# A change to a kernel

A Trainium2 kernel in Tile. Each change is traced through the code before it is run; then its result is given, and at the end why.

## The inputs

From the reference program:

~~~python
D_MODEL = 1024
BATCH = 1
SEQ = 512
DEPTH = 1
HEAD_DIM = 64
FOX_HEADS = 8
FOX_WIDTH = FOX_HEADS * HEAD_DIM
DIFF_HEADS = 4
DIFF_QK_DIM = 64
DIFF_V_DIM = 2 * DIFF_QK_DIM
DIFF_WIDTH = DIFF_HEADS * DIFF_V_DIM
MIX_WIDTH = FOX_WIDTH + DIFF_WIDTH
D_FF = ((8 * D_MODEL + 767) // 768) * 256
BLOCK_Q = 128
EPS = 1e-6
NEG_INF = -1e30
SPLIT_SIZES = (
    FOX_WIDTH,
    FOX_WIDTH,
    FOX_WIDTH,
    FOX_HEADS,
    2 * DIFF_HEADS * DIFF_QK_DIM,
    2 * DIFF_HEADS * DIFF_QK_DIM,
    DIFF_WIDTH,
)
IN_WIDTH = sum(SPLIT_SIZES)
GRID_W = 64
NA_HEADS = 8
NA_HEAD_DIM = 64
D_ATTN = NA_HEADS * NA_HEAD_DIM
NA_KH = 8
NA_KW = 16
Q_BLOCK_W = 16
K_BLOCK_W = 2 * NA_KW
N_COL_BLOCKS = GRID_W // Q_BLOCK_W
CONV_CH = 512
CONV_K = 31
D_FF_2 = 2816
FFN_CONV_K = 3
D_IN = 3 * D_ATTN + 2 * CONV_CH + 2 * D_MODEL
NEG = -1e30
_drawn_inputs = setup_inputs
def setup_inputs(seed=0):
    out = dict(first_inputs(seed))
    for name, value in second_inputs(seed + 1).items():
        if name != "x":
            out[name + "_2"] = value
    return out
def setup_inputs(seed=0):
    import zlib
    import numpy as np
    out = dict(_drawn_inputs(seed))
    spreads = {}
    factors = {'lambda_k1': 2.77,
     'lambda_q2': 2.911,
     'diff_norm_g': 4.305,
     'ffn_norm_g': 3.79,
     'b_in_2': 7.908,
     'rpb_2': 7.176,
     'conv_dw_b_2': 8.0,
     'conv_ln_g_2': 2.676,
     'conv_ln_b_2': 21.683,
     'ffn_dw_b_2': 7.623}
    for name, (base, spread) in spreads.items():
        noise = np.random.default_rng([zlib.crc32(name.encode()), seed]).standard_normal(out[name].shape)
        drawn = base * np.exp(spread * noise) if base else spread * noise
        out[name] = __import__('jax').numpy.asarray(drawn.astype(out[name].dtype))
    for name, factor in factors.items():
        out[name] = (out[name] * factor).astype(out[name].dtype)
    return out
~~~

## The kernel

This version passes the check below.

~~~python
import math
from contextlib import ExitStack
import numpy as np
import concourse.bacc as bacc
import concourse.bass as bass
import concourse.tile as tile
from concourse import mybir
from concourse.bass_utils import run_bass_kernel_spmd as _run
F32 = mybir.dt.float32
F32R = mybir.dt.float32r
BF16 = mybir.dt.bfloat16
I32 = mybir.dt.int32
AF = mybir.ActivationFunctionType
ALU = mybir.AluOpType
PSUM = bass.MemoryType.PSUM
DRAM = bass.MemoryType.DRAM
P = 128
T = 512
D = 1024
KD = D // P
FF = 2816
KF = FF // P
EPS = 1e-6
NEG = -(2.0 ** 100)
LAM_INIT = 0.8 - 0.6 * math.exp(-0.3 * 0)
CONV_K = 31
CONV_B = 4
_VEC = {}
_n = 0
for _name, _cols in (
    ("gffn", 8), ("gfin", 8), ("n1", 8), ("n2", 8), ("nf", 8), ("bin", 32),
    ("cw", 4 * CONV_K), ("cb", 4), ("lg", 4), ("lb", 4), ("fw", 44 * 3), ("fb", 44),
    ("dg", 1), ("bf", 1),
):
    _VEC[_name] = (_n, _cols)
    _n += _cols
NVEC = _n
C_ID, C_MASK, C_DIST, NCST = 0, 128, 256, 768
def body(tc, A, out):
    nc = tc.nc
    act, dve, pool, pe = nc.scalar, nc.vector, nc.gpsimd, nc.tensor
    ctx = ExitStack()
    con = ctx.enter_context(tc.tile_pool(name="con", bufs=1))
    wp = ctx.enter_context(tc.tile_pool(name="wp", bufs=3))
    sm = ctx.enter_context(tc.tile_pool(name="sm", bufs=2))
    ps = ctx.enter_context(tc.tile_pool(name="ps", bufs=4, space=PSUM))
    dr = ctx.enter_context(tc.tile_pool(name="dr", bufs=2, space=DRAM))
    def bank(tag, name, cols=512):
        return ps.tile([P, 512], F32, tag=tag, name=name)[:, :cols]
    def copy_hi(dst, src, scale=1.0):
        act.activation(dst, src, AF.Copy, scale=scale)
    nload = [0]
    def wload(src, n, shape):
        raw = wp.tile([P, 1024], F32, tag="raw", name="w_raw", bufs=2)[:, :n]
        hi = wp.tile([P, 1024], F32R, tag="whi", name="w_hi")[:, :n]
        lo = wp.tile([P, 1024], F32R, tag="wlo", name="w_lo")[:, :n]
        nc.sync.dma_start(raw, src)
        copy_hi(hi, raw)
        dve.tensor_tensor(lo, raw, hi.bitcast(F32), ALU.subtract)
        nload[0] += 1
        a, b = shape
        return (hi.rearrange("p (a b) -> p a b", a=a), lo.rearrange("p (a b) -> p a b", a=a))
    def mm3(dst, wh, wl, xh, xl, first, last):
        pe.matmul(dst, wh, xh, start=first, stop=False)
        pe.matmul(dst, wh, xl, start=False, stop=False)
        pe.matmul(dst, wl, xh, start=False, stop=last)
    def rsqrt(z, n, name):
        y = sm.tile([P, 16], F32, tag="rs_y", name=f"y_{name}", bufs=6)[:, :n]
        a = sm.tile([P, 16], F32, tag="rs_a", name=f"a_{name}")[:, :n]
        dve.tensor_scalar(y.bitcast(I32), z.bitcast(I32), -0.5, float(0x5F3759DF), ALU.mult, ALU.add)
        for _ in range(3):
            dve.tensor_tensor(a, y, y, ALU.mult)
            dve.scalar_tensor_tensor(a, a, -0.5, z, ALU.mult, ALU.mult)
            dve.scalar_tensor_tensor(y, a, 1.5, y, ALU.add, ALU.mult)
        return y
    def bcast(col, name, tag="rb"):
        d = dr.tile([T], F32, tag="bc", name=f"d_{name}", bufs=4)
        b = sm.tile([P, T], F32, tag=tag, name=f"b_{name}", bufs=1 if tag == "rb" else 2)
        nc.sync.dma_start(d.rearrange("(b p) -> p b", p=P), col)
        nc.sync.dma_start(b, d.partition_broadcast(P))
        return b, d
    cst = con.tile([P, NCST], F32, name="cst")
    vec = con.tile([P, NVEC], F32, name="vec")
    xres = con.tile([P, KD + 1, T], F32, name="xres")
    at0 = [0]
    def X(k):
        return xres[:, (at0[0] + k) % 9, :]
    xh = con.tile([P, KD, T], F32R, name="xh")
    xl = con.tile([P, KD, T], F32R, name="xl")
    ident = cst[:, C_ID:C_ID + P]
    idb = con.tile([P, P], BF16, name="idb")
    maskb = con.tile([P, P], BF16, name="maskb")
    ones = con.tile([P, 1], F32, name="ones")
    def V(name, k=0, n=1):
        o = _VEC[name][0]
        return vec[:, o + k:o + k + n]
    g1 = con.tile([P, KD], F32, name="g1")
    nc.sync.dma_start(g1, A["g1"])
    dve.memset(ones, 1.0)
    tmp = ctx.enter_context(tc.tile_pool(name="tmp", bufs=2))
    class Stats:
        def __init__(self, name):
            self.name = name
            self.acc = None
        def add(self, src, scale=1.0):
            if self.acc is None:
                self.acc = tmp.tile([P, T], F32, tag="acc", name=f"acc_{self.name}")
                act.activation(self.acc, src, AF.Square, scale=scale)
                return
            sq = tmp.tile([P, T], F32, tag="sq", name=f"sq_{self.name}")
            act.activation(sq, src, AF.Square, scale=scale)
            pool.tensor_tensor(self.acc, self.acc, sq, ALU.add)
        def column(self, mul=1.0 / D, eps=EPS):
            t = bank("B", f"st_{self.name}", 4)
            for b in range(4):
                pe.matmul(t[:, b:b + 1], self.acc[:, b * P:(b + 1) * P], ones, start=True, stop=True)
            z = sm.tile([P, 4], F32, tag="z", name=f"z_{self.name}", bufs=4)
            dve.tensor_scalar(z, t, mul, eps, ALU.mult, ALU.add)
            return z
    def split(k, g):
        copy_hi(xh[:, k, :], X(k), g)
        dve.scalar_tensor_tensor(xl[:, k, :], X(k), g, xh[:, k, :].bitcast(F32), ALU.mult, ALU.subtract)
    def group_kouter(w, g, banks):
        n = len(banks)
        kk = 8 // n
        for kp in range(KD // kk):
            wh, wl = wload(w[g, kp], 1024, (kk, n * P))
            for q in range(kk):
                k = kp * kk + q
                for j, t in enumerate(banks):
                    c = slice(j * P, (j + 1) * P)
                    mm3(t, wh[:, q, c], wl[:, q, c], xh[:, k, :], xl[:, k, :], k == 0, k == KD - 1)
    def group_tokens(w, banks, before=None, after=None):
        for kp in range(KD // 2):
            if before:
                before(kp)
            wh, wl = wload(w[kp], 1024, (2, 512))
            for q in range(2):
                k = kp * 2 + q
                for b, t in enumerate(banks):
                    th, tl = xh[:, k, b * P:(b + 1) * P], xl[:, k, b * P:(b + 1) * P]
                    pe.matmul(t, th, wh[:, q, :], start=k == 0, stop=False)
                    pe.matmul(t, th, wl[:, q, :], start=False, stop=False)
                    pe.matmul(t, tl, wh[:, q, :], start=False, stop=k == KD - 1)
            if after:
                after(kp)
    def block_inner(w, m, kn, oh, ol, t, per=8):
        for k0 in range(0, kn, per):
            n = min(per, kn - k0)
            wh, wl = wload(w[m, :, k0 * P:(k0 + n) * P], n * P, (n, P))
            for q in range(n):
                k = k0 + q
                mm3(t, wh[:, q, :], wl[:, q, :], oh[:, k, :], ol[:, k, :], k == 0, k == kn - 1)
    def qk_split(pair, S, K, qsrc, ksrc, bq=None, bk=None):
        for c in (0, 1):
            r = slice(64 * c, 64 * c + 64)
            o = slice(64 - 64 * c, 128 - 64 * c)
            if bq is None:
                copy_hi(S[c][r, 0, :], qsrc[r])
                pool.tensor_tensor(S[c][r, 1, :], qsrc[r], S[c][r, 0, :].bitcast(F32), ALU.subtract)
                copy_hi(K[c][r, :], ksrc[r])
                dve.tensor_tensor(K[c][o, :], ksrc[r], K[c][r, :].bitcast(F32), ALU.subtract)
            else:
                act.activation(S[c][r, 0, :], qsrc[r], AF.Identity, bias=bq[r])
                dve.scalar_tensor_tensor(S[c][r, 1, :], qsrc[r], bq[r], S[c][r, 0, :].bitcast(F32), ALU.add, ALU.subtract)
                act.activation(K[c][r, :], ksrc[r], AF.Identity, bias=bk[r])
                dve.scalar_tensor_tensor(K[c][o, :], ksrc[r], bk[r], K[c][r, :].bitcast(F32), ALU.add, ALU.subtract)
            nc.sync.dma_start(S[c][o, :, :].bitcast(F32), S[c][r, :, :].bitcast(F32))
    a1 = ExitStack()
    ap = a1.enter_context(tc.tile_pool(name="a1", bufs=1))
    at = a1.enter_context(tc.tile_pool(name="a1t", bufs=2))
    mix = ap.tile([P, KD, T], F32, name="mix")
    st = Stats("n1")
    def load_x(kp):
        for k in (2 * kp, 2 * kp + 1):
            nc.sync.dma_start(X(k), A["x"][k * P:(k + 1) * P, :])
            split(k, g1[:, k:k + 1])
    def stat_x(kp):
        for k in (2 * kp, 2 * kp + 1):
            st.add(X(k))
    vb = [bank("A", f"fv{b}") for b in range(4)]
    group_tokens(A["w_fv"], vb, load_x, stat_x)
    wfr = ap.tile([P, KD, 8], F32, name="wfr")
    wfl = at.tile([P, KD, 64], F32R, name="wfl", tag="bc")
    nc.sync.dma_start(vec, A["vec"])
    nc.sync.dma_start(wfr, A["w_flog"])
    nc.sync.dma_start(cst, A["cst"])
    pool.memset(wfl.bitcast(F32), 0.0)
    copy_hi(wfl[:, :, 0:8], wfr)
    dve.tensor_tensor(wfl[:, :, 32:40], wfr, wfl[:, :, 0:8].bitcast(F32), ALU.subtract)
    r1 = rsqrt(st.column(), 4, "n1")
    rb, _ = bcast(r1, "n1")
    fl = bank("B", "flog")
    pe.matmul(fl[0:64, :], wfl[:, 0, :], xh[:, 0, :], start=True, stop=False)
    for k in range(KD):
        pe.matmul(fl[0:8, :], wfl[:, k, 0:8], xl[:, k, :], start=False, stop=False)
        if k:
            pe.matmul(fl[0:64, :], wfl[:, k, :], xh[:, k, :], start=False, stop=k == KD - 1)
    fvh = ap.tile([P, 4, 4, 192], F32R, name="fvh", tag="vh")
    fvl = ap.tile([P, 4, 4, 192], F32R, name="fvl", tag="vl")
    for t in (fvh, fvl):
        pool.memset(t[:, :, :, 64:128].bitcast(F32), 0.0)
    def v_evac(t, b, vh, vl, col):
        for c in (0, 1):
            s = t.rearrange("p (q c d) -> p q c d", q=4, c=2)[:, :, c, :]
            o = slice(128 * c, 128 * c + 64)
            copy_hi(vh[:, b, :, o], s, col)
            dve.scalar_tensor_tensor(vl[:, b, :, o], s, col, vh[:, b, :, o].bitcast(F32), ALU.mult, ALU.subtract)
    for b in range(4):
        v_evac(vb[b], b, fvh, fvl, r1[:, b:b + 1])
    act.activation(idb, ident, AF.Copy)
    act.activation(maskb, cst[:, C_MASK:C_MASK + P], AF.Copy)
    def row(name):
        return at.tile([8, T], F32, tag="pe", name=name, bufs=4)
    fz = row("fz")
    act.activation(fz, fl[32:40, :], AF.Copy)
    dve.tensor_tensor(fz, fl[0:8, :], fz, ALU.add)
    dve.tensor_tensor(fz, fz, rb[0:8, :], ALU.mult)
    fa, fm = row("fa"), row("fm")
    act.activation(fa, fz, AF.Abs, bias=V("bf")[0:8])
    dve.tensor_scalar(fm, fz, V("bf")[0:8], 0.0, ALU.add, ALU.min)
    act.activation(fa, fa, AF.Exp, scale=-1.0)
    act.activation(fa, fa, AF.Ln, bias=ones[0:8])
    dve.tensor_tensor(fm, fm, fa, ALU.subtract)
    cur = fm
    for s in range(9):
        d = 1 << s
        nxt = row(f"cs{s}")
        pool.tensor_copy(nxt[:, 0:d], cur[:, 0:d])
        dve.tensor_tensor(nxt[:, d:], cur[:, d:], cur[:, :T - d], ALU.add)
        cur = nxt
    nxt = row("c8")
    dve.tensor_scalar(nxt, cur, -8.0, None, ALU.mult)
    cd = dr.tile([8, T], F32, name="cd", bufs=1)
    nc.sync.dma_start(cd, nxt)
    pt_slots = []
    for i in range(2):
        h = ap.tile([P, 11, P], F32R, name=f"pth{i}")
        l = ap.tile([P, 11, P], F32R, name=f"ptl{i}")
        pool.memset(h[:, 0, :].bitcast(F32), 0.0)
        pool.memset(l[:, 0, :].bitcast(F32), 0.0)
        pt_slots.append((h, l))
    npt = [0]
    def transposed(pt):
        h, l = pt_slots[npt[0] % 2]
        npt[0] += 1
        for o, items in ((1, [(0, 0), (1, 0), (2, 0), (3, 0)]), (5, [(1, 1), (2, 1), (3, 1), (3, 3)]), (9, [(2, 2), (3, 2)])):
            t = bank("B", "ptr")
            n = len(items) * P
            for x, (i, j) in enumerate(items):
                pe.transpose(t[:, x * P:(x + 1) * P], pt[i][:, j * P:(j + 1) * P], ident)
            ho = h[:, o:o + len(items), :].rearrange("p a b -> p (a b)")
            lo = l[:, o:o + len(items), :].rearrange("p a b -> p (a b)")
            copy_hi(ho, t[:, :n])
            dve.tensor_tensor(lo, t[:, :n], ho.bitcast(F32), ALU.subtract)
        return h, l
    PV = ((0, slice(1, 5), 0), (1, slice(5, 8), 128), (2, slice(9, 11), 256), (3, slice(0, 9, 8), 256))
    def values(dst, vh, vl, h, l, first, last):
        for j, s, t0 in PV:
            o = dst[:, t0:].rearrange("p (a b) -> p a b", b=P)
            pe.matmul(o, vh(j), h[:, s, :], start=first and j == 0, stop=False)
            pe.matmul(o, vh(j), l[:, s, :], start=False, stop=False)
            pe.matmul(o, vl(j), h[:, s, :], start=False, stop=last and j == 3)
    def softmax_block(t, n, bias, p, rs):
        nm = sm.tile([P, 1], F32, tag="nm", name="nm", bufs=6)
        dve.tensor_tensor_reduce(p[:, :n], t[:, :n], bias, -0.125, 3.0e38, ALU.add, ALU.min, nm)
        act.activation(p[:, :n], p[:, :n], AF.Exp, bias=nm, scale=-1.0, accum_out=rs)
    def qk_proj(w, p, name, tag="A"):
        qb, kb = bank(tag, f"{name}q{p}"), bank(tag, f"{name}k{p}")
        group_kouter(w, p, (qb, kb))
        qf = at.tile([P, T], F32, tag="qf", name=f"{name}qf{p}", bufs=1)
        kf = at.tile([P, T], F32, tag="kf", name=f"{name}kf{p}", bufs=1)
        dve.tensor_tensor(qf, qb, rb, ALU.mult)
        dve.tensor_tensor(kf, kb, rb, ALU.mult)
        S = [at.tile([P, 2, T], F32R, tag="S", name=f"{name}S{p}{c}", bufs=3) for c in (0, 1)]
        K = [at.tile([P, T], F32R, tag="K", name=f"{name}K{p}{c}", bufs=3) for c in (0, 1)]
        qk_split(p, S, K, qf, kf)
        return S, K
    def causal_scores(S, K, i, mask):
        t = bank("B", "sc")
        n = max(256, (i + 1) * P)
        q = slice(i * P, (i + 1) * P)
        pe.matmul(t[:, :n], S[:, 0, q], K[:, :n], start=True, stop=False)
        pe.matmul(t[:, :n], S[:, 1, q], K[:, :n], start=False, stop=not mask)
        if mask:
            pe.matmul(t[:, q], idb, maskb, start=False, stop=True)
        return t
    def fox(p, S, K):
        o = bank("B", f"fo{p}")
        for c in (0, 1):
            h = 2 * p + c
            bc = at.tile([P, T], F32, tag="bc", name=f"bc{h}")
            nc.sync.dma_start(bc, cd[h, :].partition_broadcast(P))
            pt = []
            rs = sm.tile([P, 4], F32, tag="rsum", name=f"rs{h}", bufs=3)
            for i in range(4):
                t = causal_scores(S[c], K[c], i, True)
                e = at.tile([P, T], F32, tag="pe", name=f"p{h}{i}", bufs=4)
                softmax_block(t, (i + 1) * P, bc[:, :(i + 1) * P], e, rs[:, i:i + 1])
                pt.append(e)
            rr = sm.tile([P, 4], F32, tag="rrec", name=f"rr{h}", bufs=3)
            dve.reciprocal(rr, rs)
            for i in range(4):
                n = (i + 1) * P
                dve.tensor_scalar(pt[i][:, :n], pt[i][:, :n], rr[:, i:i + 1], None, ALU.mult)
            th, tl = transposed(pt)
            v = slice(64 * c, 64 * c + 128)
            values(o, lambda j: fvh[:, j, p, v], lambda j: fvl[:, j, p, v], th, tl, c == 0, c == 1)
        act.activation(mix[:, p, :], o, AF.Copy)
    for p in range(4):
        S, K = qk_proj(A["w_fqk"], p, "f", "A" if p else "B")
        fox(p, S, K)
    lam = sm.tile([P, 2], F32, tag="lam", name="lam", bufs=1)
    lt = sm.tile([P, 64], F32, tag="lt", name="lt", bufs=1)
    lv = sm.tile([P, 4, 64], F32, tag="lv", name="lv", bufs=1)
    nc.sync.dma_start(lv.rearrange("p a b -> p (a b)"), A["lam"].partition_broadcast(P))
    for i in (0, 1):
        a, b = lv[:, 2 * i], lv[:, 2 * i + 1]
        dve.tensor_tensor(lt, a, b, ALU.mult)
        dve.tensor_reduce(lam[:, i:i + 1], lt, mybir.AxisListType.X, ALU.add)
    act.activation(lam, lam, AF.Exp)
    nlam = sm.tile([P, 1], F32, tag="nlam", name="nlam", bufs=1)
    dve.tensor_tensor(nlam, lam[:, 1:2], lam[:, 0:1], ALU.subtract)
    dve.tensor_scalar(nlam, nlam, -LAM_INIT, None, ALU.add)
    dg2 = sm.tile([P, 1], F32, tag="dg2", name="dg2", bufs=1)
    dve.tensor_scalar(dg2, V("dg"), 1.0 - LAM_INIT, None, ALU.mult)
    dq0 = qk_proj(A["w_dqk"], 0, "d")
    db = [bank("A", f"dv{b}") for b in range(4)]
    group_tokens(A["w_dv"], db)
    dvh = ap.tile([P, 4, 4, P], F32R, name="dvh", tag="vh")
    dvl = ap.tile([P, 4, 4, P], F32R, name="dvl", tag="vl")
    for b in range(4):
        t = db[b].rearrange("p (h d) -> p h d", h=4)
        copy_hi(dvh[:, b], t, r1[:, b:b + 1])
        dve.scalar_tensor_tensor(dvl[:, b], t, r1[:, b:b + 1], dvh[:, b].bitcast(F32), ALU.mult, ALU.subtract)
    def diff(h, S, K):
        slope = 2.0 ** (-8.0 * (h + 1) / 4)
        bias = at.tile([P, T], F32, tag="bc", name=f"ab{h}")
        dve.tensor_scalar(bias, cst[:, C_DIST:C_DIST + T], -8.0 * slope, None, ALU.mult)
        dve.tensor_tensor(bias[:, T - P:], bias[:, T - P:], cst[:, C_MASK:C_MASK + P], ALU.add)
        rs = sm.tile([P, 2, 4], F32, tag="drs", name=f"drs{h}")
        pt = []
        for i in range(4):
            n = (i + 1) * P
            es = []
            for c in (0, 1):
                t = causal_scores(S[c], K[c], i, False)
                e = at.tile([P, T], F32, tag="pe" if c == 0 else "pe2", name=f"d{h}{i}{c}", bufs=4 if c == 0 else 2)
                softmax_block(t, n, bias[:, T - n:], e, rs[:, c, i:i + 1])
                es.append(e)
            m = sm.tile([P, 1], F32, tag="dm", name=f"dm{h}{i}", bufs=3)
            dve.reciprocal(m, rs[:, 1, i:i + 1])
            dve.scalar_tensor_tensor(m, m, nlam, rs[:, 0, i:i + 1], ALU.mult, ALU.mult)
            dve.scalar_tensor_tensor(es[0][:, :n], es[1][:, :n], m, es[0][:, :n], ALU.mult, ALU.add)
            pt.append(es[0])
        th, tl = transposed(pt)
        o = bank("B", f"do{h}")
        values(o, lambda j: dvh[:, j, h, :], lambda j: dvl[:, j, h, :], th, tl, True, True)
        sq = tmp.tile([P, T], F32, tag="sq", name=f"dsq{h}")
        act.activation(sq, o, AF.Square)
        ov = mix[:, 4 + h, :]
        act.activation(ov, o, AF.Copy)
        t = bank("B", f"dss{h}", 4)
        for b in range(4):
            pe.matmul(t[:, b:b + 1], sq[:, b * P:(b + 1) * P], ones, start=True, stop=True)
        e2 = sm.tile([P, 4], F32, tag="e2", name=f"e2{h}")
        dve.scalar_tensor_tensor(e2, rs[:, 0, :], EPS, rs[:, 0, :], ALU.mult, ALU.mult)
        z = sm.tile([P, 4], F32, tag="z", name=f"dz{h}", bufs=4)
        dve.scalar_tensor_tensor(z, t, 1.0 / P, e2, ALU.mult, ALU.add)
        y = rsqrt(z, 4, f"d{h}")
        yb, _ = bcast(y, f"d{h}", tag="drb")
        dve.scalar_tensor_tensor(ov, ov, dg2, yb, ALU.mult, ALU.mult)
    nxt_sk = dq0
    for h in range(4):
        cur_sk = nxt_sk
        if h < 3:
            nxt_sk = qk_proj(A["w_dqk"], h + 1, "d")
        diff(h, *cur_sk)
    for k in range(KD):
        copy_hi(xh[:, k, :], mix[:, k, :])
        dve.tensor_tensor(xl[:, k, :], mix[:, k, :], xh[:, k, :].bitcast(F32), ALU.subtract)
    def residual(m, t):
        dve.tensor_tensor(X(m), t, X(m), ALU.add)
    def rows_cols(t):
        return t.rearrange("p (r g c) -> p r g c", g=4, c=16)
    def cols_rows(t):
        return t.rearrange("p (g r c) -> p r g c", g=4, c=16)
    st = Stats("ffn")
    ob = [bank("A", f"wo{m}") for m in range(4)]
    group_kouter(A["w_out_a"], 0, ob)
    done = []
    for m in range(4):
        residual(m, ob[m])
        st.add(X(m))
    for m in range(4, 8):
        t = bank("B", f"wo{m}")
        block_inner(A["w_out_b"], m - 4, KD, xh, xl, t)
        residual(m, t)
        st.add(X(m))
    a1.close()
    for m in range(8):
        split(m, V("gffn", m))
    def ffn_pools():
        f = ExitStack()
        fp = f.enter_context(tc.tile_pool(name="ff", bufs=1))
        ft = f.enter_context(tc.tile_pool(name="fft", bufs=2))
        hh = fp.tile([P, KF, T], F32R, name="hh")
        hl = fp.tile([P, KF, T], F32R, name="hl")
        return f, ft, hh, hl
    f1, ft, hh, hl = ffn_pools()
    r = None
    for g in range(KF // 2):
        bk = [bank("AB"[g % 2], f"g{g}{j}") for j in range(4)]
        group_kouter(A["w_gu"], g, bk)
        if r is None:
            r = rsqrt(st.column(), 4, "ffn")
            rb, _ = bcast(r, "ffn")
        for j in (0, 1):
            k = 2 * g + j
            gt = ft.tile([P, T], F32, tag="gt", name=f"gt{k}")
            ut = ft.tile([P, T], F32, tag="ut", name=f"ut{k}")
            dve.tensor_tensor(gt, bk[j], rb, ALU.mult)
            act.activation(gt, gt, AF.Silu)
            dve.tensor_tensor(ut, bk[2 + j], gt, ALU.mult)
            pool.tensor_tensor(ut, ut, rb, ALU.mult)
            copy_hi(hh[:, k, :], ut)
            pool.tensor_tensor(hl[:, k, :], ut, hh[:, k, :].bitcast(F32), ALU.subtract)
    gg = sm.tile([P, 8], F32, tag="gg", name="gg", bufs=1)
    dve.tensor_tensor(gg, V("gfin", 0, 8), V("n1", 0, 8), ALU.mult)
    st, st2 = Stats("fin"), Stats("n1b")
    for m in range(8):
        t = bank("AB"[(m // 4) % 2], f"wd{m}")
        block_inner(A["w_down"], m, KF, hh, hl, t)
        at0[0] = 0
        old = X(m)
        at0[0] = 8
        dve.tensor_tensor(cols_rows(X(m)), rows_cols(t), rows_cols(old), ALU.add)
        st.add(X(m))
        st2.add(X(m), V("gfin", m))
        split(m, gg[:, m:m + 1])
    f1.close()
    b2 = ExitStack()
    bp = b2.enter_context(tc.tile_pool(name="b2", bufs=1))
    n2 = ExitStack()
    np_ = n2.enter_context(tc.tile_pool(name="na", bufs=1))
    at = n2.enter_context(tc.tile_pool(name="nat", bufs=2))
    u = bp.tile([P, CONV_B, T], F32, name="u")
    cu = bp.tile([P, CONV_B, T], F32, name="cu")
    seen = np_.tile([P, 2, 256], F32, name="seen")
    nc.sync.dma_start(seen.rearrange("p a b -> p (a b)"), A["seen"])
    bv = np_.tile([P, 512], F32, name="bv")
    nc.sync.dma_start(bv, A["bv"].partition_broadcast(P))
    f2 = f2b = None
    for p in range(4):
        ca, cb = bank("A", f"ca{p}"), bank("A", f"cb{p}")
        group_kouter(A["w_cab"], p, (ca, cb))
        if f2 is None:
            zf = st.column()
            ra = rsqrt(zf, 4, "fin")
            z2 = st2.column(eps=0.0)
            dve.tensor_tensor(z2, z2, ra, ALU.mult)
            dve.tensor_tensor(z2, z2, ra, ALU.mult)
            dve.tensor_scalar(z2, z2, EPS, None, ALU.add)
            rn = rsqrt(z2, 4, "n1b")
            f2 = sm.tile([P, 4], F32, tag="f2", name="f2", bufs=1)
            dve.tensor_tensor(f2, rn, ra, ALU.mult)
            f2b, _ = bcast(f2, "f2")
            rab, _ = bcast(ra, "ra", tag="drb")
        ta = at.tile([P, T], F32, tag="qf", name=f"ta{p}", bufs=1)
        tb = at.tile([P, T], F32, tag="kf", name=f"tb{p}", bufs=1)
        dve.tensor_tensor(rows_cols(ta), cols_rows(ca), cols_rows(f2b), ALU.mult)
        dve.tensor_tensor(rows_cols(tb), cols_rows(cb), cols_rows(f2b), ALU.mult)
        act.activation(tb, tb, AF.Sigmoid, bias=V("bin", 12 + p))
        dve.scalar_tensor_tensor(u[:, p, :], ta, V("bin", 8 + p), tb, ALU.add, ALU.mult)
    taps = [(p, j) for p in range(CONV_B) for j in range(CONV_K) if j != 15]
    def drip(n):
        for p, j in taps[:n]:
            s = j - 15
            o = slice(max(0, -s), T - max(0, s))
            i = slice(max(0, s), T - max(0, -s))
            dve.scalar_tensor_tensor(cu[:, p, o], u[:, p, i], V("cw", p * CONV_K + j), cu[:, p, o], ALU.mult, ALU.add)
        del taps[:n]
    for p in range(CONV_B):
        dve.tensor_scalar(cu[:, p, :], u[:, p, :], V("cw", p * CONV_K + 15), V("cb", p), ALU.mult, ALU.add)
    vb = [bank("A", f"nv{g}") for g in range(4)]
    group_tokens(A["w_nv"], vb)
    nvh = bp.tile([P, 4, 4, 192], F32R, name="nvh", tag="vh")
    nvl = bp.tile([P, 4, 4, 192], F32R, name="nvl", tag="vl")
    for t in (nvh, nvl):
        pool.memset(t[:, :, :, 64:128].bitcast(F32), 0.0)
    for g in range(4):
        vf = at.tile([P, T], F32, tag="qf", name=f"vf{g}", bufs=1)
        dve.scalar_tensor_tensor(vf, vb[g], f2[:, g:g + 1], bv, ALU.mult, ALU.add)
        for c in (0, 1):
            s = vf.rearrange("p (q c d) -> p q c d", q=4, c=2)[:, :, c, :]
            o = slice(128 * c, 128 * c + 64)
            copy_hi(nvh[:, g, :, o], s)
            pool.tensor_tensor(nvl[:, g, :, o], s, nvh[:, g, :, o].bitcast(F32), ALU.subtract)
    na_ = bp.tile([P, 2, 4, T], F32R, name="na_", tag="na")
    nah, nal = na_[:, 0], na_[:, 1]
    def to_blocks(dst, src):
        d = dst.rearrange("p (n c) -> p n c", c=16)
        s = src.rearrange("p (n c) -> p n c", c=16)
        yield d[:, :, 0:8], s[:, :, 0:8]
        yield d[:, 8:32, 8:16], s[:, 0:24, 8:16]
        yield d[:, 0:8, 8:16], s[:, 24:32, 8:16]
    def nqk(p):
        qb, kb = bank("A", f"nq{p}"), bank("A", f"nk{p}")
        group_kouter(A["w_nqk"], p, (qb, kb))
        qf = at.tile([P, T], F32, tag="qf", name=f"nqf{p}", bufs=1)
        kf = at.tile([P, T], F32, tag="kf", name=f"nkf{p}", bufs=1)
        for (d, a), (_, m) in zip(to_blocks(qf, qb), to_blocks(qf, f2b)):
            dve.tensor_tensor(d, a, m, ALU.mult)
        dve.tensor_tensor(kf, kb, f2b, ALU.mult)
        S = [at.tile([P, 2, T], F32R, tag="S", name=f"nS{p}{c}", bufs=3) for c in (0, 1)]
        K = [at.tile([P, T], F32R, tag="K", name=f"nK{p}{c}", bufs=3) for c in (0, 1)]
        qk_split(p, S, K, qf, kf, V("bin", p), V("bin", 4 + p))
        return S, K
    def neighbours(p, S, K):
        o = bank("B", f"no{p}")
        for c in (0, 1):
            h = 2 * p + c
            rs = sm.tile([P, 4], F32, tag="rsum", name=f"nrs{h}", bufs=3)
            e = at.tile([P, 4, 256], F32, tag="pe", name=f"ne{h}")
            nb = at.tile([P, 2, 256], F32, tag="nb", name=f"nb{h}", bufs=3)
            nc.sync.dma_start(nb, A["rpb"][h])
            dve.scalar_tensor_tensor(nb, nb, 8.0, seen, ALU.mult, ALU.add)
            for half in (0, 1):
                t = bank("B", "nsc")
                for x in (0, 1):
                    b = 2 * half + x
                    tt = t[:, x * 256:(x + 1) * 256]
                    if b == 0:
                        keys = K[c].rearrange("p (g n) -> p g n", g=4)[:, 0:4:3, :]
                        tt = tt.rearrange("p (g n) -> p g n", g=2)
                    else:
                        keys = K[c][:, (b - 1) * P:(b + 1) * P]
                    q = slice(b * P, (b + 1) * P)
                    pe.matmul(tt, S[c][:, 0, q], keys, start=True, stop=False)
                    pe.matmul(tt, S[c][:, 1, q], keys, start=False, stop=True)
                for x in (0, 1):
                    b = 2 * half + x
                    softmax_block(t[:, x * 256:(x + 1) * 256], 256, nb[:, 1 if b == 0 else 0, :], e[:, b, :], rs[:, b:b + 1])
            rr = sm.tile([P, 4], F32, tag="rrec", name=f"nrr{h}", bufs=3)
            dve.reciprocal(rr, rs)
            for b in range(4):
                dve.tensor_scalar(e[:, b, :], e[:, b, :], rr[:, b:b + 1], None, ALU.mult)
            parts = []
            for par, order in ((0, (0, 0, 1, 0)), (1, (1, 1, 0, 1))):
                t = bank("B", "nptr")
                for b in range(4):
                    pe.transpose(t[:, b * P:(b + 1) * P], e[:, b, order[b] * P:(order[b] + 1) * P], ident)
                th = at.tile([P, 4, P], F32R, tag=f"th{par}", name=f"nth{h}{par}", bufs=1)
                tl = at.tile([P, 4, P], F32R, tag=f"tl{par}", name=f"ntl{h}{par}", bufs=1)
                tf = t.rearrange("p (a b) -> p a b", a=4)
                copy_hi(th, tf)
                dve.tensor_tensor(tl, tf, th.bitcast(F32), ALU.subtract)
                parts.append((th, tl))
            v = slice(64 * c, 64 * c + 128)
            for g, par, bl in ((0, 0, slice(0, 2)), (2, 0, slice(2, 4)), (1, 1, slice(1, 3)), (3, 1, slice(0, 4, 3))):
                th, tl = parts[par]
                d = o.rearrange("p (a b) -> p a b", a=4)[:, bl, :]
                pe.matmul(d, nvh[:, g, p, v], th[:, bl, :], start=c == 0 and g == 0, stop=False)
                pe.matmul(d, nvh[:, g, p, v], tl[:, bl, :], start=False, stop=False)
                pe.matmul(d, nvl[:, g, p, v], th[:, bl, :], start=False, stop=c == 1 and g == 3)
        for (s, dh), (_, dl) in zip(to_blocks(o, nah[:, p, :]), to_blocks(o, nal[:, p, :])):
            copy_hi(dh, s)
            dve.tensor_tensor(dl, s, dh.bitcast(F32), ALU.subtract)
    for p in range(4):
        S, K = nqk(p)
        neighbours(p, S, K)
        drip(8)
    n2.close()
    for k in range(KD):
        dve.scalar_tensor_tensor(X(k), X(k), V("gfin", k), rab, ALU.mult, ALU.mult)
    mp = ExitStack()
    mpool = mp.enter_context(tc.tile_pool(name="mg", bufs=1))
    mt = mp.enter_context(tc.tile_pool(name="mgt", bufs=2))
    m1 = mpool.tile([P, KD, T], F32, name="m1")
    mh = mpool.tile([P, KD, T], F32R, name="mh")
    def gate(w, wb, oh, ol, m, bias, name):
        tg, tb = bank("A", f"{name}g{m}"), bank("B", f"{name}b{m}")
        block_inner(w, m, KD, xh, xl, tg)
        block_inner(wb, m, 4, oh, ol, tb)
        s = mt.tile([P, T], F32, tag="gs", name=f"{name}s{m}")
        dve.tensor_tensor(s, tg, f2b, ALU.mult)
        act.activation(s, s, AF.Sigmoid, bias=bias)
        return s, tb
    for m in range(KD):
        s, t = gate(A["w_ga"], A["w_na"], nah, nal, m, V("bin", 16 + m), "a")
        dve.tensor_tensor(m1[:, m, :], s, t, ALU.mult)
        drip(12)
    ml = bp.tile([P, KD, T], F32R, name="ml", tag="na")
    sacc = tmp.tile([P, T], F32, tag="acc", name="lnacc")
    pool.tensor_tensor(sacc, cu[:, 0, :], cu[:, 1, :], ALU.add)
    for p in (2, 3):
        pool.tensor_tensor(sacc, sacc, cu[:, p, :], ALU.add)
    t = bank("B", "lnm", 4)
    for b in range(4):
        pe.matmul(t[:, b:b + 1], sacc[:, b * P:(b + 1) * P], ones, start=True, stop=True)
    mu = sm.tile([P, 4], F32, tag="z", name="mu", bufs=4)
    dve.tensor_scalar(mu, t, 1.0 / 512, None, ALU.mult)
    mub, _ = bcast(mu, "mu", tag="drb")
    st = Stats("ln")
    for p in range(CONV_B):
        dve.tensor_tensor(cu[:, p, :], cu[:, p, :], mub, ALU.subtract)
        st.add(cu[:, p, :])
    rl = rsqrt(st.column(1.0 / 512), 4, "ln")
    rlb, _ = bcast(rl, "ln", tag="drb")
    ch = bp.tile([P, 4, T], F32R, name="ch", tag="vh")
    cl = bp.tile([P, 4, T], F32R, name="cl", tag="vl")
    for p in range(CONV_B):
        pool.tensor_tensor(cu[:, p, :], cu[:, p, :], rlb, ALU.mult)
        act.activation(cols_rows(u[:, p, :]), rows_cols(cu[:, p, :]), AF.Silu, bias=V("lb", p), scale=V("lg", p))
        copy_hi(ch[:, p, :], u[:, p, :])
        pool.tensor_tensor(cl[:, p, :], u[:, p, :], ch[:, p, :].bitcast(F32), ALU.subtract)
    for m in range(KD):
        s, t = gate(A["w_gb"], A["w_cv"], ch, cl, m, V("bin", 24 + m), "b")
        dve.tensor_tensor(s, s, t, ALU.mult)
        pool.tensor_tensor(s, s, m1[:, m, :], ALU.add)
        copy_hi(mh[:, m, :], s)
        dve.tensor_tensor(ml[:, m, :], s, mh[:, m, :].bitcast(F32), ALU.subtract)
    st = Stats("n2")
    ob = [bank("A", f"xo{m}") for m in range(4)]
    xh_, xl_ = xh, xl
    for kp in range(4):
        wh, wl = wload(A["w_out2_a"][0, kp], 1024, (2, 512))
        for q in range(2):
            k = kp * 2 + q
            for j, t in enumerate(ob):
                c = slice(j * P, (j + 1) * P)
                mm3(t, wh[:, q, c], wl[:, q, c], mh[:, k, :], ml[:, k, :], k == 0, k == KD - 1)
    def after(m, t):
        at0[0] = 8
        old = X(m)
        at0[0] = 7
        dve.tensor_tensor(rows_cols(X(m)), cols_rows(t), cols_rows(old), ALU.add)
        st.add(X(m))
        split(m, V("n2", m))
    for m in range(4):
        after(m, ob[m])
    for m in range(4, 8):
        t = bank("B", f"xo{m}")
        block_inner(A["w_out2_b"], m - 4, KD, mh, ml, t)
        after(m, t)
    mp.close()
    b2.close()
    f1, ft, hh, hl = ffn_pools()
    r = None
    for g in range(KF // 2):
        bk = [bank("AB"[g % 2], f"v{g}{j}") for j in range(4)]
        group_kouter(A["w_up"], g, bk)
        if r is None:
            r = rsqrt(st.column(), 4, "n2")
            rb, _ = bcast(r, "n2")
        for j in (0, 1):
            k = 2 * g + j
            cv = []
            for x, blk in ((0, k), (1, KF + k)):
                s = ft.tile([P, T], F32, tag=f"cs{x}", name=f"cs{x}{k}")
                d = ft.tile([P, T], F32, tag=f"cd{x}", name=f"cd{x}{k}")
                dve.tensor_tensor(s, bk[2 * x + j], rb, ALU.mult)
                dve.tensor_scalar(d, s, V("fw", blk * 3 + 1), V("fb", blk), ALU.mult, ALU.add)
                dve.scalar_tensor_tensor(d[:, 1:], s[:, :T - 1], V("fw", blk * 3), d[:, 1:], ALU.mult, ALU.add)
                dve.scalar_tensor_tensor(d[:, :T - 1], s[:, 1:], V("fw", blk * 3 + 2), d[:, :T - 1], ALU.mult, ALU.add)
                cv.append(d)
            act.activation(cv[0], cv[0], AF.Gelu)
            pool.tensor_tensor(cv[0], cv[0], cv[1], ALU.mult)
            copy_hi(hh[:, k, :], cv[0])
            pool.tensor_tensor(hl[:, k, :], cv[0], hh[:, k, :].bitcast(F32), ALU.subtract)
    st = Stats("nf")
    for m in range(8):
        t = bank("AB"[(m // 4) % 2], f"xd{m}")
        block_inner(A["w_down2"], m, KF, hh, hl, t)
        residual(m, t)
        st.add(X(m))
    r = rsqrt(st.column(), 4, "nf")
    rb, _ = bcast(r, "nf")
    for k in range(KD):
        dve.scalar_tensor_tensor(X(k), X(k), V("nf", k), rb, ALU.mult, ALU.mult)
        nc.sync.dma_start(out[k * P:(k + 1) * P, :], X(k))
    f1.close()
    ctx.close()
def _groups(w, n):
    k, m = w.shape
    kk = 8 // n
    w = w.reshape(n, kk, P, m // (P * n), P * n)
    return np.ascontiguousarray(w.transpose(3, 0, 2, 1, 4).reshape(m // (P * n), n, P, 1024))
def _blocks(w):
    k, m = w.shape
    return np.ascontiguousarray(w.reshape(k // P, P, m // P, P).transpose(2, 1, 0, 3).reshape(m // P, P, k))
def _tokens(w):
    return np.ascontiguousarray(w.reshape(4, 2, P, 512).transpose(0, 2, 1, 3).reshape(4, P, 1024))
def _cols(v):
    return np.asarray(v).reshape(-1, P).T
def _pairs(a, b, w):
    n = a.stop - a.start
    k = w.shape[0]
    x = np.stack([w[:, a].reshape(k, n // P, P), w[:, b].reshape(k, n // P, P)], axis=2)
    return x.reshape(k, 2 * n)
def _quads(a, b):
    k, n = a.shape
    x = np.stack([a.reshape(k, n // 256, 256), b.reshape(k, n // 256, 256)], axis=2)
    return x.reshape(k, 2 * n)
def _neighbour_index():
    q = np.arange(P)
    r, cl = q[:, None] // 16, q[:, None] % 16
    key = np.arange(256)
    kr = (key[None, :] % P) // 16
    kcl = (key[None, :] // P) * 16 + key[None, :] % 16
    row = kr - r + 7
    seen = np.zeros((P, 2, 256), bool)
    col = np.zeros((P, 2, 256), np.int64)
    d = kcl - np.where(cl < 8, cl + 8, cl - 8)
    seen[:, 0] = (d >= 0) & (d < 16)
    col[:, 0] = d + 7
    c = np.where(cl < 8, cl, cl + 48)
    kc = np.where(kcl < 16, kcl, kcl + 32)
    seen[:, 1] = (cl < 8) == (kcl < 16)
    col[:, 1] = kc - c + 15
    row = np.broadcast_to(row[:, None, :], seen.shape)
    return np.where(seen, row, 0), np.where(seen, col, 0), seen
def _constants():
    c = np.zeros((P, NCST), np.float32)
    i = np.arange(P)
    c[:, C_ID:C_ID + P] = np.eye(P)
    c[:, C_MASK:C_MASK + P] = np.where(i[None, :] > i[:, None], NEG, 0.0)
    c[:, C_DIST:C_DIST + T] = i[:, None] - (np.arange(T)[None, :] - (T - P))
    return c
def _arrays(x):
    f = {k: np.asarray(v, dtype=None) for k, v in x.items()}
    a = {}
    a["x"] = np.ascontiguousarray(f["x"][0].T)
    w = f["w_in"][0]
    a["w_fqk"] = _groups(_pairs(slice(0, 512), slice(512, 1024), w), 2)
    a["w_fv"] = _tokens(w[:, 1024:1536])
    a["w_flog"] = np.ascontiguousarray(w[:, 1536:1544].reshape(KD, P, 8).transpose(1, 0, 2))
    a["w_dqk"] = _groups(_pairs(slice(1544, 2056), slice(2056, 2568), w), 2)
    a["w_dv"] = _tokens(w[:, 2568:3080])
    a["w_out_a"] = _groups(f["w_out"][0][:, :512], 4)
    a["w_out_b"] = _blocks(f["w_out"][0][:, 512:])
    a["w_gu"] = _groups(_quads(f["w_gate"][0], f["w_up"][0]), 4)
    a["w_down"] = _blocks(f["w_down"][0])
    w = f["w_in_2"][0]
    a["w_nqk"] = _groups(_pairs(slice(0, 512), slice(512, 1024), w), 2)
    a["w_nv"] = _tokens(w[:, 1024:1536])
    a["w_cab"] = _groups(_pairs(slice(1536, 2048), slice(2048, 2560), w), 2)
    a["w_ga"] = _blocks(w[:, 2560:3584])
    a["w_gb"] = _blocks(w[:, 3584:4608])
    a["w_na"] = _blocks(f["w_na_out_2"][0])
    a["w_cv"] = _blocks(f["w_conv_out_2"][0])
    a["w_out2_a"] = _groups(f["w_out_2"][0][:, :512], 4)
    a["w_out2_b"] = _blocks(f["w_out_2"][0][:, 512:])
    a["w_up"] = _groups(_quads(f["w_up_2"][0][:, :FF], f["w_up_2"][0][:, FF:]), 4)
    a["w_down2"] = _blocks(f["w_down_2"][0])
    vec = np.zeros((P, NVEC), np.float32)
    def put(name, v):
        o, n = _VEC[name]
        vec[:, o:o + n] = v
    a["g1"] = np.ascontiguousarray(_cols(f["mix_norm_g"]))
    for name, key in (("gffn", "ffn_norm_g"), ("gfin", "final_norm_g"), ("n1", "norm1_g_2"), ("n2", "norm2_g_2"), ("nf", "norm_f_g_2")):
        put(name, _cols(f[key]))
    b = f["b_in_2"][0]
    put("bin", _cols(np.concatenate([b[:1024], b[1536:]])))
    a["bv"] = np.ascontiguousarray(b[1024:1536])
    put("cw", f["conv_dw_w_2"][0].T.reshape(4, P, CONV_K).transpose(1, 0, 2).reshape(P, -1))
    put("cb", _cols(f["conv_dw_b_2"]))
    put("lg", _cols(f["conv_ln_g_2"]))
    put("lb", _cols(f["conv_ln_b_2"]))
    put("fw", f["ffn_dw_w_2"][0].T.reshape(44, P, 3).transpose(1, 0, 2).reshape(P, -1))
    put("fb", _cols(f["ffn_dw_b_2"]))
    put("dg", f["diff_norm_g"][0][:, None])
    o, _ = _VEC["bf"]
    vec[0:8, o] = f["b_forget"][0]
    lam = np.concatenate([f[k][0] for k in ("lambda_q1", "lambda_k1", "lambda_q2", "lambda_k2")])
    a["lam"] = lam
    a["vec"] = vec
    a["cst"] = _constants()
    row, col, seen = _neighbour_index()
    a["seen"] = np.where(seen, 0.0, NEG).astype(np.float32).reshape(P, 512)
    g = f["rpb_2"][0][:, row, col]
    a["rpb"] = np.ascontiguousarray(np.where(seen, g, np.float32(0.0)))
    return a
def kernel(**inputs):
    nc = bacc.Bacc("TRN2", target_bir_lowering=False, num_devices=1)
    arrays = {f"in_{k}_dram": v for k, v in _arrays(inputs).items()}
    A = {
        k[3:-5]: nc.dram_tensor(k, v.shape, mybir.dt.from_np(v.dtype), kind="ExternalInput").ap()
        for k, v in arrays.items()
    }
    out = nc.dram_tensor("out_0_dram", (D, T), F32, kind="ExternalOutput").ap()
    with tile.TileContext(nc) as tc:
        body(tc, A, out)
    r = _run(nc, [arrays], core_ids=[0])
    return np.ascontiguousarray(r.results[0]["out_0_dram"].T).reshape(1, T, D)
~~~

## The check

Each version is built for the chip and then run in the instruction-level simulator with its race detector on. The run must end, and the outputs must be finite and agree with the reference within bounds. A version can fail by a data race, a semaphore race, a deadlock, NaN or inf, wrong values, a read of memory that it has not written, or a refusal by the build. The simulator fills memory that was never written with NaN and refuses most reads of bytes that still belong to an earlier tile. Tile gives a tile its slot at its first write; tiles of one tag take their slots in the order in which the code first writes them, while other ready work may be reordered; a deadlock over slots is found when the kernel is built. The race detector takes semaphore waits and drains, with what follows from them, as order. Queue order serves between TensorE's matmuls and transposes, except in the row-tile case below; on another engine it does not order a compute instruction's write after an earlier compute instruction's read, whatever the distance. It also counts as data races, when nothing orders them, two engines on one PSUM bank and 32-partition quadrant, reads included; two matmuls from different row tiles of one tiling mode into one bank and quadrant; and two Pool instructions in which different Q7 cores both read or both write the same 16 partitions, the cores being counted from each operand's start partition. A wait on an engine's compute instruction covers its earlier compute instructions. Most reads of SBUF or PSUM bytes last written under another tensor's name are refused, padding included.

## Change 1, to the kernel above

~~~diff
--- before.py
+++ after.py
@@ -50,14 +50,16 @@
     def copy_hi(dst, src, scale=1.0):
         act.activation(dst, src, AF.Copy, scale=scale)
     nload = [0]
+    share = [0]
     def wload(src, n, shape):
         raw = wp.tile([P, 1024], F32, tag="raw", name="w_raw", bufs=2)[:, :n]
         hi = wp.tile([P, 1024], F32R, tag="whi", name="w_hi")[:, :n]
         lo = wp.tile([P, 1024], F32R, tag="wlo", name="w_lo")[:, :n]
         nc.sync.dma_start(raw, src)
         copy_hi(hi, raw)
-        dve.tensor_tensor(lo, raw, hi.bitcast(F32), ALU.subtract)
         nload[0] += 1
+        eng = pool if share[0] and nload[0] % share[0] == 0 else dve
+        eng.tensor_tensor(lo, raw, hi.bitcast(F32), ALU.subtract)
         a, b = shape
         return (hi.rearrange("p (a b) -> p a b", a=a), lo.rearrange("p (a b) -> p a b", a=a))
     def mm3(dst, wh, wl, xh, xl, first, last):
@@ -159,7 +161,7 @@
                 copy_hi(S[c][r, 0, :], qsrc[r])
                 pool.tensor_tensor(S[c][r, 1, :], qsrc[r], S[c][r, 0, :].bitcast(F32), ALU.subtract)
                 copy_hi(K[c][r, :], ksrc[r])
-                dve.tensor_tensor(K[c][o, :], ksrc[r], K[c][r, :].bitcast(F32), ALU.subtract)
+                pool.tensor_tensor(K[c][o, :], ksrc[r], K[c][r, :].bitcast(F32), ALU.subtract)
             else:
                 act.activation(S[c][r, 0, :], qsrc[r], AF.Identity, bias=bq[r])
                 dve.scalar_tensor_tensor(S[c][r, 1, :], qsrc[r], bq[r], S[c][r, 0, :].bitcast(F32), ALU.add, ALU.subtract)
@@ -446,11 +448,13 @@
     at = n2.enter_context(tc.tile_pool(name="nat", bufs=2))
     u = bp.tile([P, CONV_B, T], F32, name="u")
     cu = bp.tile([P, CONV_B, T], F32, name="cu")
+    cv = bp.tile([P, CONV_B, T], F32, name="cv")
     seen = np_.tile([P, 2, 256], F32, name="seen")
     nc.sync.dma_start(seen.rearrange("p a b -> p (a b)"), A["seen"])
     bv = np_.tile([P, 512], F32, name="bv")
     nc.sync.dma_start(bv, A["bv"].partition_broadcast(P))
     f2 = f2b = None
+    share[0] = 2
     for p in range(4):
         ca, cb = bank("A", f"ca{p}"), bank("A", f"cb{p}")
         group_kouter(A["w_cab"], p, (ca, cb))
@@ -472,14 +476,25 @@
         dve.tensor_tensor(rows_cols(tb), cols_rows(cb), cols_rows(f2b), ALU.mult)
         act.activation(tb, tb, AF.Sigmoid, bias=V("bin", 12 + p))
         dve.scalar_tensor_tensor(u[:, p, :], ta, V("bin", 8 + p), tb, ALU.add, ALU.mult)
-    taps = [(p, j) for p in range(CONV_B) for j in range(CONV_K) if j != 15]
-    def drip(n):
+    taps = [(p, j) for p in range(CONV_B) for j in range(CONV_K) if j != 15 and j % 4]
+    taps2 = [(p, j) for p in range(CONV_B) for j in range(CONV_K) if j % 4 == 0]
+    def tap_ranges(j):
+        s = j - 15
+        return slice(max(0, -s), T - max(0, s)), slice(max(0, s), T - max(0, -s))
+    def drip(n, n2):
         for p, j in taps[:n]:
-            s = j - 15
-            o = slice(max(0, -s), T - max(0, s))
-            i = slice(max(0, s), T - max(0, -s))
+            o, i = tap_ranges(j)
             dve.scalar_tensor_tensor(cu[:, p, o], u[:, p, i], V("cw", p * CONV_K + j), cu[:, p, o], ALU.mult, ALU.add)
-        del taps[:n]
+        for p, j in taps2[:n2]:
+            o, i = tap_ranges(j)
+            if j == 0:
+                pool.memset(cv[:, p, 0:15], 0.0)
+                act.activation(cv[:, p, o], u[:, p, i], AF.Copy, scale=V("cw", p * CONV_K + j))
+                continue
+            t = tmp.tile([P, T], F32, tag="sq", name=f"tap{p}_{j}")
+            act.activation(t[:, o], u[:, p, i], AF.Copy, scale=V("cw", p * CONV_K + j))
+            pool.tensor_tensor(cv[:, p, o], cv[:, p, o], t[:, o], ALU.add)
+        del taps[:n], taps2[:n2]
     for p in range(CONV_B):
         dve.tensor_scalar(cu[:, p, :], u[:, p, :], V("cw", p * CONV_K + 15), V("cb", p), ALU.mult, ALU.add)
     vb = [bank("A", f"nv{g}") for g in range(4)]
@@ -524,7 +539,8 @@
             e = at.tile([P, 4, 256], F32, tag="pe", name=f"ne{h}")
             nb = at.tile([P, 2, 256], F32, tag="nb", name=f"nb{h}", bufs=3)
             nc.sync.dma_start(nb, A["rpb"][h])
-            dve.scalar_tensor_tensor(nb, nb, 8.0, seen, ALU.mult, ALU.add)
+            pool.tensor_scalar(nb, nb, 8.0, 0.0, ALU.mult, ALU.add)
+            pool.tensor_tensor(nb, nb, seen, ALU.add)
             for half in (0, 1):
                 t = bank("B", "nsc")
                 for x in (0, 1):
@@ -569,7 +585,7 @@
     for p in range(4):
         S, K = nqk(p)
         neighbours(p, S, K)
-        drip(8)
+        drip(10, 4)
     n2.close()
     for k in range(KD):
         dve.scalar_tensor_tensor(X(k), X(k), V("gfin", k), rab, ALU.mult, ALU.mult)
@@ -589,9 +605,12 @@
     for m in range(KD):
         s, t = gate(A["w_ga"], A["w_na"], nah, nal, m, V("bin", 16 + m), "a")
         dve.tensor_tensor(m1[:, m, :], s, t, ALU.mult)
-        drip(12)
+        drip(8, 2)
     ml = bp.tile([P, KD, T], F32R, name="ml", tag="na")
     sacc = tmp.tile([P, T], F32, tag="acc", name="lnacc")
+    drip(len(taps), len(taps2))
+    for p in range(CONV_B):
+        pool.tensor_tensor(cu[:, p, :], cu[:, p, :], cv[:, p, :], ALU.add)
     pool.tensor_tensor(sacc, cu[:, 0, :], cu[:, 1, :], ALU.add)
     for p in (2, 3):
         pool.tensor_tensor(sacc, sacc, cu[:, p, :], ALU.add)
@@ -614,6 +633,7 @@
         act.activation(cols_rows(u[:, p, :]), rows_cols(cu[:, p, :]), AF.Silu, bias=V("lb", p), scale=V("lg", p))
         copy_hi(ch[:, p, :], u[:, p, :])
         pool.tensor_tensor(cl[:, p, :], u[:, p, :], ch[:, p, :].bitcast(F32), ALU.subtract)
+    share[0] = 0
     for m in range(KD):
         s, t = gate(A["w_gb"], A["w_cv"], ch, cl, m, V("bin", 24 + m), "b")
         dve.tensor_tensor(s, s, t, ALU.mult)
~~~

### Trace

**Step 1. The hunks, in order.**
- `wload`: adds the counter `share`; the subtraction into `lo` moves after `nload[0] += 1` and goes to `pool` on every `share[0]`-th load. Tags raw, whi, wlo.
- `qk_split`: the `K[c][o, :]` subtraction moves from `dve` to `pool`, when `bq is None`.
- New tile `cv` `[P, CONV_B, T]` F32 in pool `b2`; `share[0] = 2`.
- Taps split into `taps` (DVE into `cu`) and `taps2` (ACT product into a `tmp` "sq" tile, Pool add into `cv`); `drip` takes two counts.
- `nb` is scaled and masked by two Pool instructions.
- `drip(10, 4)`, `drip(8, 2)`, a final `drip`, then Pool adds of `cv` into `cu`.
- `share[0] = 0` before the second gate loop.

**Step 2. `wload` on Pool.** Operands are `raw`, `hi` and `lo`, all SBUF tiles, so the Pool ban on PSUM is not touched. Pool already writes an F32R result at `nvl`. The load counter increments before the test, so with `share[0] = 2` even counts go to Pool and odd ones to DVE; with 0 the `and` short-circuits before the modulo. Each `lo` is written once in full width `n`. Slots of raw are freed by ACT and by whichever engine subtracts, and Tile tracks both. Nothing wrong here.

**Step 3. `K[c][o, :]` on Pool.** For c = 0, r is 0:64 and o is 64:128; for c = 1 the reverse. Do different Q7 cores meet on the same partitions? Counting cores from each operand's start, `kf[0:64]` is read by cores 0-3 for c = 0 and `kf[64:128]` by cores 0-3 for c = 1: disjoint partitions. The writes go to K0[64:128] and K1[0:64], separate tiles. On slot reuse (three K slots, so index 3 with c = 1 returns to index 0's slot), the new write must follow the PE reads of the old tile, which themselves follow the old Pool write. The input and output begin at different partitions, which the check's wording of "each operand's start partition" provides for; the Trainium skill does not say it is refused. Inputs `kf[r]` and `K[c][r]` start alike. No fault established.

**Step 4. The tap lists.** j % 4 == 0 gives 0, 4, ..., 28: 8 per p, 32 in all. The rest without 15: 31 - 8 - 1 = 22 per p, 88 in all. Calls: 4 × 10 + 8 × 8 = 104, at least 88; 4 × 4 + 8 × 2 = 32, exact. The final `drip(0, 0)` does nothing. The first trip handles (0,0), (0,4), (0,8), (0,12); (0,0) has s = -15, o = 15:512, i = 0:497, and `pool.memset(cv[:, p, 0:15], 0.0)` fills the remainder, so every byte of `cv[:, 0]` is written before the first add. A middle item, j = 16: s = 1, o = 0:511, i = 1:512. The last, j = 28: s = 13, o = 0:499, i = 13:512; the add reads only `t[:, o]`, which ACT just wrote. The parameter `n2` shadows the ExitStack only inside `drip`, so `n2.close()` is intact. The later `cv = []` comes after the last call of `drip`. Values agree with the old sum apart from rounding order.

**Step 5. Ordering of taps.** ACT reads `u`, and later ACT overwrites `u` with Silu; Tile records that as WAR, and the path through `cv`, `cu`, the mean and the Silu input also separates them. The "sq" tag has two slots taken in code order, each freed by its Pool add. `sacc` is requested before the final `drip` but takes its slot at its first write, after the adds. No cycle shows.

**Step 6. `nb`.** `pool.tensor_scalar(nb, nb, 8.0, 0.0, ...)` and the add of `seen` use SBUF at partition 0, full height, so the same core owns the same partitions in both. The value is 8·nb + seen as before.

**Step 7. Does the new `cv` fit?** It costs 4 × 512 × 4 = 8192 bytes per partition, so the sum is needed. At the time of `neighbours`, these pools are open:
- con: cst 3072, vec 386 × 4 = 1544 padded to 1568, xres 9 × 2048 = 18432, xh and xl 32768, idb and maskb 512, ones 32, g1 32: 56416.
- wp: raw 2 × 4096, whi and wlo 3 × 4096 each: 32768.
- sm: rb 2048, drb 4096, rs_y 384, rs_a 128, z 128, nm 192, rsum and rrec 192, lv 1024, lt 256, lam, nlam, dg2, gg, f2 at 32 each 160, drs 64, dm 96, e2 64: 8832.
- tmp: acc 4096, sq 4096: 8192.

Together 106208.
- b2: u 8192, cu 8192, cv 8192, vh 4 × 4 × 192 × 4 = 12288, vl 12288, na 2 × 4 × 512 × 4 = 16384: 65536.
- na: seen 2048, bv 2048: 4096.
- nat: qf and kf 4096, S 3 × 4096 = 12288, K 3 × 2048 = 6144, pe 2 × 4096 = 8192, nb 3 × 2048 = 6144, th0, th1, tl0, tl1 8192: 45056.

Total: 106208 + 65536 + 49152 = 220896 bytes.

**Step 8. Against the limit.** The Trainium skill's SBUF page gives 224 KiB active per partition, about 208 KiB usable after the 16 KiB descriptor scratch: 212992 bytes. The new total exceeds it by 7904. Without `cv` the same phase was 212704, 288 bytes below. The second FFN phase checks the accounting: hh and hl 90112, four fft tags × 2 × 2048 = 16384, plus 106208, is again 212704. Two phases ending just under 212992 fit a kernel sized to that bound.

Could lifetimes rescue it? `u`, `cu`, `cv`, `nvh`, `nvl` and `na_` are all in use across the `neighbours` loop, and every pool listed closes only later. The finished small sm tiles (lam, lt, lv and the like) come to under 2 KiB, which does not cover 7904. No buffer count is lowered by the diff to pay for `cv`.

**Step 9. Weighing.** The instruction moves and index ranges hold up. The overrun is independent of schedule and arises at build time, before any run. The one reservation is whether the builder's bound really is 208 KiB and not the full 224 KiB, in which 220896 would fit; the two sums of 212704 speak for the lower bound. Forecast: the build will refuse the kernel for lack of SBUF space when the `na`/`nat` pools stand over `b2` with `cv` in it.

Verdict before the run: the build refuses it (chance of passing: 14 in 100).

### Result

The version was refused by the build.

~~~text
ValueError: Not enough space for pool "nat" with 44 kb per partition, max_allocated=0 in MemoryType.SB. There was 36.125 kb per partition left
  Pool allocated at kernel.py:448
  line 813, in kernel: body(tc, A, out)
  line 703, in body: ctx.close()
~~~

## Trying a fix

Steps 7 and 8 found it: `cv` adds 8 kb to `b2`, so "nat" needs 44 kb against 36.125 left, 7.875 short. A repair must free those 7.875 kb; one reused row in the idle ninth `xres` block costs no space.

~~~diff
--- before.py
+++ after.py
@@ -449,5 +449,5 @@
     u = bp.tile([P, CONV_B, T], F32, name="u")
     cu = bp.tile([P, CONV_B, T], F32, name="cu")
-    cv = bp.tile([P, CONV_B, T], F32, name="cv")
+    cv = X(KD)
     seen = np_.tile([P, 2, 256], F32, name="seen")
     nc.sync.dma_start(seen.rearrange("p a b -> p (a b)"), A["seen"])
@@ -489,10 +489,12 @@
             o, i = tap_ranges(j)
             if j == 0:
-                pool.memset(cv[:, p, 0:15], 0.0)
-                act.activation(cv[:, p, o], u[:, p, i], AF.Copy, scale=V("cw", p * CONV_K + j))
+                pool.memset(cv[:, 0:15], 0.0)
+                act.activation(cv[:, o], u[:, p, i], AF.Copy, scale=V("cw", p * CONV_K + j))
                 continue
             t = tmp.tile([P, T], F32, tag="sq", name=f"tap{p}_{j}")
             act.activation(t[:, o], u[:, p, i], AF.Copy, scale=V("cw", p * CONV_K + j))
-            pool.tensor_tensor(cv[:, p, o], cv[:, p, o], t[:, o], ALU.add)
+            pool.tensor_tensor(cv[:, o], cv[:, o], t[:, o], ALU.add)
+            if j == 28:
+                pool.tensor_tensor(cu[:, p, :], cu[:, p, :], cv, ALU.add)
         del taps[:n], taps2[:n2]
     for p in range(CONV_B):
@@ -610,6 +612,4 @@
     sacc = tmp.tile([P, T], F32, tag="acc", name="lnacc")
     drip(len(taps), len(taps2))
-    for p in range(CONV_B):
-        pool.tensor_tensor(cu[:, p, :], cu[:, p, :], cv[:, p, :], ALU.add)
     pool.tensor_tensor(sacc, cu[:, 0, :], cu[:, 1, :], ALU.add)
     for p in (2, 3):
~~~

Without the `b2` tile, "nat" has 44.125 kb for its 44. With `at0[0]` at 8, `X(KD)` is block 7, idle until `after` writes it. Each p folds into `cu` at j = 28 before j = 0 of the next p rewrites the row, an order Tile tracks. The new reuse and the earlier Pool fold change only the rounding order. The main risk is a fault hidden behind the allocation, such as the `qk_split` move with its differing start partitions. Chance of passing: 79 in 100.

The patched version passed the check.

The run confirms the accounting: with `cv` out of `b2`, the pools are placed, and the one-row reuse passes the race detector and the value bounds. The patched version was not run on a chip. The patch cures the overrun and keeps every engine move of the change. It gives up the separate row per p: each p's first write of the row waits for the previous fold into `cu`, which one row requires. No other place needs mending.

## Why change 1 failed

A pool must fit in what the pools open beneath it leave of each partition. The rule is the message's, and the Trainium skill's SBUF page gives about 208 KiB as usable. It is settled at allocation, whatever the schedule. Before the change, the same `nat` stood over a `b2` without `cv` and fitted with 128 bytes to spare; nothing else protected these lines.

On a chip. The build refuses this version, so no program exists and nothing reaches a chip.

The trace in hindsight. The forecast was right. Steps 7 and 8 decided it: the growth of `cv` and the 45056 bytes of `nat` are exact. Step 8 is false in two margins. "exceeds it by 7904" should be 44 − 36.125 kb = 8064 bytes, and "288 bytes below" should be 128. Step 7's pools below `nat` sum to 175840, and with the 36992 left that makes 212832, which is 160 short of 212992. Nothing printed says whether a tile or the bound accounts for the 160. Step 8's search for a rescue by lifetimes overlooked the idle block of `xres` and that `taps2` works through one p at a time. The doubt in step 9 about the full 224 KiB is settled by the message. The Pool subtraction weighed in step 3 stays in the patched version, which passed.

To carry over. When a change adds or enlarges a tile in a pool that is open together with others, add up all pools open at the fullest point in bytes against the usable SBUF, and treat a hand-made margin of a few hundred bytes as uncertain.
